# A change to a kernel

A Trainium2 kernel in Tile for eight cores. Each change is traced through the code before it is run; then its result is given, and at the end why.

## The inputs

From the reference program:

~~~python
D_MODEL = 2048
BATCH = 1
SEQ = 512
DEPTH = 1
W_CONV = D_MODEL // 2
CONV_GROUPS = 8
W_MLSTM = D_MODEL - W_CONV
N_HEADS_M = 4
HEAD_DIM_M = W_MLSTM // N_HEADS_M
CONV_WIDTH = 3
CHUNK = 64
D_FF = 5632
LN_EPS = 1e-5
HEAD_NORM_EPS = 1e-6
N_IN = 3 * W_CONV + 4 * W_MLSTM + 2 * N_HEADS_M
kernel_name = "hybrid_shortconv_mlstm_convffn_deepnorm"
_drawn_inputs = setup_float32
def setup_float32(seed: int = 0) -> dict:
    key = jax.random.key(0)
    ks = jax.random.split(key, 16)
    beta = (8 * DEPTH) ** -0.25
    nrm = jax.random.normal
    x = nrm(ks[0], (BATCH, SEQ, D_MODEL), jnp.float32)
    col_scale = jnp.ones((N_IN,), jnp.float32)
    col_scale = col_scale.at[2 * W_CONV:3 * W_CONV].set(beta)
    col_scale = col_scale.at[3 * W_CONV + 2 * W_MLSTM:3 * W_CONV + 3 * W_MLSTM].set(beta)
    w_in = nrm(ks[1], (DEPTH, D_MODEL, N_IN), jnp.float32) * (D_MODEL ** -0.5) * col_scale
    b_i = 0.1 * nrm(ks[2], (DEPTH, N_HEADS_M), jnp.float32)
    b_f = jnp.linspace(3.0, 6.0, N_HEADS_M, dtype=jnp.float32) + 0.1 * nrm(ks[3], (DEPTH, N_HEADS_M), jnp.float32)
    b_gates = jnp.concatenate([b_i, b_f], axis=-1)
    w_sc_conv = nrm(ks[4], (DEPTH, CONV_WIDTH, W_CONV), jnp.float32) * (CONV_WIDTH ** -0.5)
    mh_gain = 1.0 + 0.02 * nrm(ks[5], (DEPTH, W_MLSTM), jnp.float32)
    w_out = nrm(ks[6], (DEPTH, D_MODEL, D_MODEL), jnp.float32) * (D_MODEL ** -0.5) * beta
    ln1_g = 1.0 + 0.02 * nrm(ks[7], (DEPTH, D_MODEL), jnp.float32)
    ln1_b = 0.02 * nrm(ks[8], (DEPTH, D_MODEL), jnp.float32)
    w_up = nrm(ks[9], (DEPTH, D_MODEL, 2 * D_FF), jnp.float32) * (D_MODEL ** -0.5)
    w_ffn_conv = nrm(ks[10], (DEPTH, CONV_WIDTH, 2 * D_FF), jnp.float32) * (CONV_WIDTH ** -0.5)
    b_ffn_conv = 0.02 * nrm(ks[11], (DEPTH, 2 * D_FF), jnp.float32)
    w_down = nrm(ks[12], (DEPTH, D_FF, D_MODEL), jnp.float32) * (D_FF ** -0.5) * beta
    ln2_g = 1.0 + 0.02 * nrm(ks[13], (DEPTH, D_MODEL), jnp.float32)
    ln2_b = 0.02 * nrm(ks[14], (DEPTH, D_MODEL), jnp.float32)
    return {"x": x, "w_in": w_in, "b_gates": b_gates, "w_sc_conv": w_sc_conv,
            "mh_gain": mh_gain, "w_out": w_out, "ln1_g": ln1_g, "ln1_b": ln1_b,
            "w_up": w_up, "w_ffn_conv": w_ffn_conv, "b_ffn_conv": b_ffn_conv,
            "w_down": w_down, "ln2_g": ln2_g, "ln2_b": ln2_b}
def setup_float32(seed=0):
    import zlib
    import numpy as np
    out = dict(_drawn_inputs(seed))
    spreads = {}
    factors = {'mh_gain': 21.367,
     'ln1_g': 2.709,
     'ln1_b': 2.721,
     'b_ffn_conv': 6.774,
     'ln2_g': 7.7,
     'ln2_b': 7.74}
    for name, (base, spread) in spreads.items():
        noise = np.random.default_rng([zlib.crc32(name.encode()), seed]).standard_normal(out[name].shape)
        drawn = base * np.exp(spread * noise) if base else spread * noise
        out[name] = __import__('jax').numpy.asarray(drawn.astype(out[name].dtype))
    for name, factor in factors.items():
        out[name] = (out[name] * factor).astype(out[name].dtype)
    return out
def setup_inputs():
    return {k: jnp.asarray(v).astype(jnp.bfloat16) for k, v in setup_float32(0).items()}
~~~

## The kernel

This version passes the check below. Lines that stand in the diff are not repeated here, as marked.

~~~python
from concourse import bass, mybir
from concourse.libnrt import (
    PhysicalAddress,
    TRN2_NUM_CORES_PER_NODE,
    get_dma_mask_from_physical,
    logical_to_physical_core_id,
)
S = 512
D = 2048
FF = 5632
ALPHA = 2.0 ** 0.25
LN_EPS = 1e-5
HN_EPS = 1e-6
GROUPS = [list(range(8))]
NODE = TRN2_NUM_CORES_PER_NODE
def input_shard_spec():
    c = ("core_a", "core_b", "hbm")
    p = ("hbm", "core_a", "core_b")
    return {
        "x": (None, None, "hbm"),
        "w_in": (None, "hbm", None),
        "w_out": (None, None, p),
        "w_down": (None, None, p),
        "w_sc_conv": (None, None, c),
        "mh_gain": (None, c),
        "ln2_g": (None, p),
        "ln2_b": (None, p),
    }
def _col(r):
    return 4 * (r % 2) + r // 2
def _partners(node_id_4):
    phys = [logical_to_physical_core_id(lg, node_id_4, trn_type="TRN2") for lg in range(NODE)]
    out = {}
    for lg, p in enumerate(phys):
        q = phys[lg ^ 1]
        out[p] = (q, get_dma_mask_from_physical(p, q))
    return out
def kernel(tc, ins, outs):
    nc = tc.nc
    bf = mybir.dt.bfloat16
    f32 = mybir.dt.float32
    A = mybir.ActivationFunctionType
    M = mybir.AluOpType
    E = mybir.EngineType
    ds = bass.ds
    pid = nc.partition_id()
    x, w_in, w_up, w_dn, w_out = ins["x"], ins["w_in"], ins["w_up"], ins["w_down"], ins["w_out"]
    same = _partners(0) == _partners(1)
    ctxs = []
    def enter(c):
        v = c.__enter__()
        ctxs.append(c)
# ... lines 53 to 59 stand in the diff
    wua = P.tile([128, 2, 8, 2, CA], bf, name="wua")
    wub = P.tile([128, 2, 8, 2, 704 - CA], bf, name="wub")
    wuh = P.tile([128, 2, 8, 2, 64], bf, name="wuh")
    zg = [P.tile([128, 8, S], bf, name=f"zg{j}") for j in range(2)]
    prm = P.tile([128, 128], bf, name="prm")
    prb = P.tile([64, 128], bf, name="prb")
    pe_ = P.tile([128, 36], f32, name="pe_")
    pf = P.tile([128, 44], f32, name="pf")
    gb = P.tile([128, 16, 2], bf, name="gb")
    own = P.tile([128, 2, 2], f32, name="own")
    idb = P.tile([128, 128], bf, name="idb")
    idf = P.tile([128, 128], f32, name="idf")
    onesf = P.tile([128, 128], f32, name="onesf")
    triu = P.tile([128, 128], f32, name="triu")
    mhalf = P.tile([128, 4], f32, name="mhalf")
    l2g = P.tile([128, 256], bf, name="l2g")
    l2b = P.tile([128, 256], bf, name="l2b")
    zb = P.tile([128, 2, S], bf, name="zb")
    x1a = P.tile([128, 2, S], bf, name="x1a")
    rbc = P.tile([128, S], f32, name="rbc")
    nbc = P.tile([128, S], f32, name="nbc")
    GB = P.tile([128, 11, 2], f32, name="GB")
    stg = P.tile([128, 8, 8], f32, name="stg")
    junk = P.tile([1, 4], f32, name="junk")
    early_cm = tc.sbuf_pool(name="early", bufs=1)
    EP = early_cm.__enter__()
    w1_cm = tc.sbuf_pool(name="wk1", bufs=2)
    W = w1_cm.__enter__()
    xT = EP.tile([128, 8, S], bf, name="xT")
    wo = EP.tile([128, 16, 256], bf, name="wo")
    ycv = EP.tile([128, 8, S], bf, name="ycv")
    yml = EP.tile([128, 8, S], bf, name="yml")
    sqk = EP.tile([128, 4, S], bf, name="sqk")
    rqk = EP.tile([128, 4, S], bf, name="rqk")
    mqk = EP.tile([128, 4, S], bf, name="mqk")
    sgt = EP.tile([128, 4, 8], f32, name="sgt")
    rgt = EP.tile([128, 4, 8], f32, name="rgt")
    sv = EP.tile([128, 2, S], bf, name="sv")
    rv = EP.tile([128, 2, S], bf, name="rv")
    sx = [EP.tile([128, S], bf, name=f"sx{i}") for i in range(4)]
    rx = [EP.tile([128, S], bf, name=f"rx{i}") for i in range(4)]
    vall = EP.tile([128, 2, 4, 128], bf, name="vall")
    onesb = EP.tile([128, 1], bf, name="onesb")
    win = EP.tile([128, 8, 7, 256], bf, name="win")
    wg = EP.tile([128, 8, 8], bf, name="wg")
    warm = EP.tile([128, S], bf, name="warm")
    head = pid // 2
    par = pid % 2
    enter(tc.manual_schedule())
    nc.vector.memset(warm[:], 0.0)
    wir = w_in[0, :, 0:7168].rearrange("(k p) (j c) -> p k j c", p=128, j=7)
    def load_win(k0, kn, j, e=nc.sync):
        e.dma_start(out=win[:, k0:k0 + kn, j, :], in_=wir[:, k0:k0 + kn, j, ds(head * 256, 256)])
    ahead = nc.scalar.partition_id() // 2
    for k in range(8):
        nc.sync.dma_start_transpose(out=xT[:, k, :], in_=x[0, :, k * 128:(k + 1) * 128])
        nc.scalar.dma_start(out=win[:, k, 3:6, :], in_=wir[:, k, 3:6, ds(ahead * 256, 256)])
    nc.gpsimd.dma_start(out=wg[:], in_=w_in[0, :, 7168:7176].rearrange("(k p) c -> p k c", p=128))
    nc.vector.memset(onesf[:], 1.0)
    nc.gpsimd.affine_select(out=idf[:], in_=onesf[:], pattern=[[1, 128]], compare_op=M.is_equal,
                            fill=0.0, base=0, channel_multiplier=-1)
    nc.gpsimd.affine_select(out=triu[:], in_=onesf[:], pattern=[[1, 128]], compare_op=M.is_ge,
                            fill=0.0, base=0, channel_multiplier=-1)
    bgt = P.tile([128, 8], bf, name="bgt")
    bg = P.tile([128, 2], f32, name="bg")
    nc.gpsimd.dma_start(out=bgt[:], in_=ins["b_gates"][0:1, :].broadcast_to([128, 8]))
    nc.gpsimd.dma_start(out=prb[0:3, :], in_=ins["w_sc_conv"][0])
    nc.gpsimd.dma_start(out=prb[3:4, :], in_=ins["mh_gain"][0:1, :])
    nc.gpsimd.dma_start(out=prb[4:20, :], in_=ins["ln1_g"][0].rearrange("(j c) -> j c", c=128))
    nc.gpsimd.dma_start(out=prb[20:36, :], in_=ins["ln1_b"][0].rearrange("(j c) -> j c", c=128))
    wfc, bfc = ins["w_ffn_conv"], ins["b_ffn_conv"]
    nc.gpsimd.memset(prm[:], 0.0)
    q = nc.gpsimd
    for h, base in ((0, 0), (1, FF)):
        for t in range(3):
            q.dma_start(out=prm[h * 15 + t * 5:h * 15 + t * 5 + 5, :],
                        in_=wfc[0, t, ds(pid * 704 + base, 640)].rearrange("(j c) -> j c", c=128))
        q.dma_start(out=prm[30:33, h * 64:h * 64 + 64], in_=wfc[0, :, ds(pid * 704 + base + 640, 64)])
        q.dma_start(out=prm[33 + 5 * h:38 + 5 * h, :],
                    in_=bfc[0, ds(pid * 704 + base, 640)].rearrange("(j c) -> j c", c=128))
        q.dma_start(out=prm[43:44, h * 64:h * 64 + 64], in_=bfc[0:1, ds(pid * 704 + base + 640, 64)])
    q.dma_start(out=l2g[:], in_=ins["ln2_g"][0:1, :].broadcast_to([128, 256]))
    q.dma_start(out=l2b[:], in_=ins["ln2_b"][0:1, :].broadcast_to([128, 256]))
    nc.vector.memset(mhalf[:], -0.5)
    nc.vector.memset(onesb[:], 1.0)
# ... lines 145 to 154 stand in the diff
    for k in range(0, 16, 2):
        nc.sync.dma_start(out=wo[:, k:k + 2, :], in_=wor[:, k:k + 2, :])
    wur = w_up[0].rearrange("(h r j p) f -> p j r h f", h=2, r=4, j=2, p=128)
    def load_up(t, c0, cn, j, st_):
        for r in range(0, 8, st_):
            for h, base in ((0, 0), (1, FF)):
                src = wur[:, j, r // 2, :, :] if st_ == 2 else wur[:, j, r // 2, r % 2:r % 2 + 1, :]
                nc.sync.dma_start(out=t[:, j, r:r + st_, h, :], in_=src[:, :, ds(pid * 704 + base + c0, cn)])
    load_up(wua, 0, CA, 0, 2)
    load_up(wua, 0, CA, 1, 2)
    load_up(wub, CA, 704 - CA, 0, 1)
    cc_cm = tc.collective(replica_groups=GROUPS,
                          shared_outs=[ycv[:], yml[:], zg[0][:], zg[1][:], stg[:], rgt[:], rqk[:], rv[:], rx[0][:], rx[1][:], rx[2][:], rx[3][:]], sems=12)
    g1t = [mm_tile() for _ in range(6)]
    gp = PT.tile([128, 4, 8], f32, name="tp", tag="tp")
    def p1(i, k):
        j, h = 3 + i // 2, i % 2
        nc.tensor.matmul(g1t[i][:], lhsT=win[:, k, j, h * 128:(h + 1) * 128], rhs=xT[:, k, :], start=(k == 0), stop=(k == 7))
    def p1g(k):
        for b in range(4):
            nc.tensor.matmul(gp[:, b, :], lhsT=xT[:, k, b * 128:(b + 1) * 128], rhs=wg[:, k, :],
                             start=False, stop=(k == 7 and b == 3))
    nc.tensor.matmul(gp[:].rearrange("p b c -> p (b c)"), lhsT=warm[:, 0:128], rhs=warm[:, 0:32], start=True, stop=False)
    KM = 5
    for k in range(KM):
        for i in range(6):
            p1(i, k)
        if k > 0:
            p1g(k - 1)
    for k in range(KM, 8):
        p1(0, k)
    for k in range(KM - 1, 8):
        p1g(k)
    for i in range(1, 6):
        for k in range(KM, 8):
            p1(i, k)
    nc.vector.tensor_copy(sgt[:], gp[:])
    nc.scalar.mul(sqk[:, 0, :], g1t[0][:], 1.0 / 16.0)
    nc.scalar.mul(sqk[:, 1, :], g1t[1][:], 1.0 / 16.0)
# ... lines 194 to 206 stand in the diff
    xdone = W.tile([128, 8], bf, name="xdone", bufs=1)
    nc.gpsimd.tensor_copy(xdone[:], xT[:, :, 0])
    cc = cc_cm.__enter__()
    sems = cc.sems
    npeer = bin(_partners(0)[0][1]).count("1")
    def pair_send(dst_ap, src, sem):
        for arm in tc.SwitchCoreId([E.Pool], n=NODE if same else 4 * NODE):
            dst, mask = _partners(arm.node_id_4 & 1)[arm.pa.phys]
            pa = PhysicalAddress.from_phys(dst)
            cc.remote_dma(dst_ap, src, remote_sem=sem, pid=pa.pnc, routing_id=pa.rid, dma_engine_mask=mask)
        cc.wait_inc(sem, npeer, acquire=[dst_ap])
    xo = W.tile([128, 2, S], bf, name="xo", bufs=1)
    nc.gpsimd.tensor_copy(xo[:], xT[:, ds(head * 2, 2), :])
    pair_send(rgt[:], sgt[:], sems[0])
    gs = W.tile([128, 4, 8], f32, name="gs", bufs=1)
    nc.vector.tensor_copy(bg[:, 0:1], bgt[:, ds(head, 1)])
    nc.vector.tensor_scalar(bg[:, 1:2], bgt[:, ds(head + 4, 1)], -1.0, None, op0=M.mult)
    nc.vector.tensor_tensor(gs[:], sgt[:], rgt[:], op=M.add)
    nc.vector.tensor_copy(sv[:, 1, :], g1t[5][:])
    pair_send(rqk[:], sqk[:], sems[1])
    pair_send(rv[:], sv[:], sems[2])
    sp_ = W.tile([128, 4], f32, name="sp_", bufs=1)
# ... lines 229 to 261 stand in the diff
        nc.gpsimd.tensor_copy(own[:, 0, :], pe_[:, ds(4 + 8 * par + 2 * head, 2)])
        nc.gpsimd.tensor_copy(own[:, 1, :], pe_[:, ds(20 + 8 * par + 2 * head, 2)])
    ch = W.tile([128, S + 2], bf, name="ch", bufs=1)
    nc.gpsimd.memset(ch[:, 0:2], 0.0)
# ... lines 266 to 279 stand in the diff
    for b in range(4):
        n = S - 128 * b
        Dm = W.tile([128, n], f32, name=f"Dm{b}", bufs=1)
        nc.scalar.activation(Dm[:, 0:n], Mb[:, b * 128:S], A.Exp, bias=acol[:, b:b + 1], scale=-1.0)
        nc.gpsimd.affine_select(out=Dm[:, 0:128], in_=Dm[:, 0:128], pattern=[[1, 128]], compare_op=M.is_ge,
                                fill=0.0, base=0, channel_multiplier=-1)
        Dms.append(Dm)
    mx = W.tile([128, 4, 128], f32, name="mx", tag="fa", bufs=3)
# ... lines 288 to 294 stand in the diff
      for b in range(4):
# ... lines 296 to 304 stand in the diff
            for s in range(b + 1):
                nc.tensor.matmul(npz.rearrange("p (h e) -> p h e", h=2), lhsT=ST[s][:, (b - s) * 128:(b - s + 1) * 128],
                                 rhs=vall[:, :, s, :], start=(s == 0), stop=(s == b))
# ... lines 308 to 316 stand in the diff
        st = W.tile([128, n], bf, name=f"st{b}", bufs=1)
        nc.vector.tensor_tensor(st[:, 0:n], spo[b], Dms[b][:, 0:n], op=M.mult)
        ST.append(st)
    for j in range(2):
        nc.gpsimd.tensor_scalar(xg[:, j, :], xo[:, j, :], own[:, 0, j:j + 1], ALPHA, op0=M.mult, op1=M.mult)
    mc = W.tile([128, 4], f32, name="mc", bufs=1)
    nc.vector.tensor_reduce(mc[:], mx[:], axis=mybir.AxisListType.X, op=M.add)
    nc.vector.tensor_tensor(mc[:], nF[:], mc[:], op=M.subtract)
# ... lines 325 to 348 stand in the diff
    nc.vector.reciprocal(dn_[:, 1], dn_[:, 0])
    nc.vector.tensor_tensor(dn_[:, 2], mv[:, :, 1], dn_[:, 1], op=M.mult)
# ... lines 351 to 363 stand in the diff
                                dn_[:, 3, b:b + 1], op0=M.subtract, op1=M.mult)
    htp = PT.tile([128, S], bf, name="tp", tag="tp")
# ... lines 366 to 375 stand in the diff
        for r in range(8):
            nc.tensor.matmul(zp[j][:], lhsT=wo[:, 8 * half + r, j * 128:(j + 1) * 128], rhs=src[:, r, :],
                             start=(half == 0 and r == 0), stop=(half == 1 and r == 7))
    def w_mm(out, i, j, r, rhs, start, stop):
        if i < 10:
            c = (i // 2) * 128
            w = wua[:, j, r, i % 2, c:c + 128] if c < CA else wub[:, j, r, i % 2, c - CA:c - CA + 128]
# ... lines 383 to 398 stand in the diff
    nc.vector.tensor_scalar(hgs[:], htp[:], hg2[:], None, op0=M.mult)
    ymm = W.tile([128, S], bf, name="ymm", bufs=1)
# ... lines 401 to 407 stand in the diff
        if j:
            zmm(1, 0, ycv)
        zmm(j, 1, yml)
        nc.vector.scalar_tensor_tensor(zs[j][:], zp[j][:], own[:, 0, j:j + 1], xg[:, j, :], op0=M.mult, op1=M.add)
        cc.remote_dma_broadcast_einops(zg[j][:], zs[j][:], remote_sem=sems[9 + j], repeat="R p f -> S p R f")
        cc.wait_inc(sems[9 + j], 16, acquire=[zg[j][:]])
        nc.vector.scalar_tensor_tensor(zb[:, j, :], xo[:, j, :], ALPHA, zp[j][:], op0=M.mult, op1=M.add)
# ... lines 415 to 420 stand in the diff
                src = sq[j][:] if o else zb[:, j, :]
                nc.tensor.matmul(stp[:, b, o:o + 1], lhsT=src[:, b * 128:(b + 1) * 128], rhs=onesb[:],
                                 start=(j == 0), stop=(j == 1))
    sts = W.tile([128, 8], f32, name="sts", bufs=1)
# ... lines 425 to 430 stand in the diff
    L_cm = tc.sbuf_pool(name="late", bufs=1)
    L = L_cm.__enter__()
    w2_cm = tc.sbuf_pool(name="wk2", bufs=2)
    W = w2_cm.__enter__()
    hg = [L.tile([128, 8, S], bf, name=f"hg{i}") for i in range(5)]
    wd = L.tile([128, 8, 5, 256], bf, name="wd")
    wdh = L.tile([128, 4, 256], bf, name="wdh")
    hh = L.tile([128, 8, S], bf, name="hh")
    st2g = L.tile([128, 4, 8, 6], f32, name="st2g")
    yog = [L.tile([128, 8, 256], bf, name=f"yog{b}") for b in range(4)]
    cc_cm = tc.collective(replica_groups=GROUPS,
                          shared_outs=[t[:] for t in hg] + [hh[0:64], st2g[:]] + [t[:] for t in yog], sems=14)
    wdr = w_dn[0].rearrange("(r f) c -> f r c", r=8)
    for h in range(2):
        nc.sync.dma_start(out=wdh[64 * h:64 * h + 64], in_=wdr[640:704].rearrange("f (r h) c -> f h r c", h=2)[:, h])
# ... lines 446 to 465 stand in the diff
    tot = W.tile([128, 4, 2], f32, name="tot", bufs=1)
    nc.vector.tensor_reduce(tot[:].rearrange("p b o -> p (b o)"), stg[:].rearrange("p r c -> p c r"),
                            axis=mybir.AxisListType.X, op=M.add)
# ... lines 469 to 493 stand in the diff
    for u in ub:
        nc.gpsimd.memset(u[:, 0:2], 0.0)
    accs = {}
    nbs = {}
    us = {}
    cnt = [0]
    def tap(i):
        return [pf[:, t * 5 + i // 2 + 15 * (i % 2):][:, 0:1] if i < 10 else pf[:, 30 + t:31 + t] for t in range(3)]
    def nbias(i):
        nb = W.tile([128, S], bf, name="nb", bufs=3)
        nc.gpsimd.tensor_scalar(nb[:], nbc[:], GB[:, i, 0:1], GB[:, i, 1:2], op0=M.mult, op1=M.add)
        nbs[i] = nb
    def s1(i):
        tt = W.tile([128, S], bf, name="tt")
        nc.vector.tensor_tensor(tt[:], ups[i][:], rbc[:], op=M.mult)
        u = ub[cnt[0] % 3]
        cnt[0] += 1
        nc.vector.tensor_tensor(u[:, 2:S + 2], tt[:], nbs[i][:], op=M.add)
        bc = pf[:, 33 + 5 * (i % 2) + i // 2:][:, 0:1] if i < 10 else pf[:, 43:44]
        a0 = W.tile([128, S], bf, name="a0")
        nc.scalar.activation(a0[:], u[:, 2:S + 2], A.Identity, scale=tap(i)[2], bias=bc)
        b1 = W.tile([128, S], bf, name="b1")
        nc.scalar.activation(b1[:], u[:, 1:S + 1], A.Copy, scale=tap(i)[1])
        us[i] = (u, a0, b1)
    def s3(i):
        u, a0, b1 = us[i]
        a1 = W.tile([128, S], bf, name="a1")
        nc.vector.tensor_tensor(a1[:], b1[:], a0[:], op=M.add)
        a2 = W.tile([128, S], bf, name="a2", bufs=4)
        nc.vector.scalar_tensor_tensor(a2[:], u[:, 0:S], tap(i)[0], a1[:], op0=M.mult, op1=M.add)
        accs[i] = a2
    sgs = {}
    def g1(i):
        sg = W.tile([128, S], bf, name="sg")
        if i == 10:
            nc.scalar.activation(sg[0:64, :], accs[10][64:128, :], A.Silu)
        else:
            nc.scalar.activation(sg[:], accs[i][:], A.Silu)
        sgs[i] = sg
    def g2(i):
        h = W.tile([128, S], bf, name="h")
        if i == 10:
            nc.vector.tensor_tensor(h[0:64, :], sgs[i][0:64, :], accs[10][0:64, :], op=M.mult)
            cc.remote_dma_broadcast_einops(hh[0:64], h[0:64, :], remote_sem=sems[5], repeat="R p f -> S p R f")
            cc.wait_inc(sems[5], 16, acquire=[hh[0:64]])
            hv = hh[:].rearrange("p (r h) f -> p h r f", h=2)
            nc.sync.dma_start(out=hv[64:128, 0], in_=hv[0:64, 1])
        else:
            jt = i // 2
            nc.vector.tensor_tensor(h[:], sgs[i][:], accs[i - 1][:], op=M.mult)
            cc.remote_dma_broadcast_einops(hg[jt][:], h[:], remote_sem=sems[jt], repeat="R p f -> S p R f")
            cc.wait_inc(sems[jt], 16, acquire=[hg[jt][:]])
    xt = [W.tile([128, S], f32, name=f"xt{j}", bufs=1) for j in range(2)]
    rq = []
    for j in range(2):
        rq += [lambda j=j: nc.gpsimd.tensor_tensor(xt[j][:], zb[:, j, :], rbc[:], op=M.mult),
# ... lines 550 to 557 stand in the diff
    def tail_(i):
        s3(i)
        if i % 2 or i == 10:
            g1(i)
        elif i % 2 == 0:
            g2(i + 1)
# ... lines 564 to 572 stand in the diff
        s1(i)
        for m_ in {2: (), 3: (4, 5)}.get(n_, (n_ + 2,)):
            if m_ < len(seq):
                nbias(seq[m_])
        if prev is not None and prev != 9:
            tail_(prev)
        if prev == 5:
            g2(10)
        for _ in range(2):
            if n_ >= 3 and rq:
                rq.pop(0)()
        if i == 9:
            tail_(9)
    tail_(8)
    dps = [mm_tile() for _ in range(4)]
    def dn_res(b):
        for j in range(2):
            nc.tensor.matmul(dps[b][:, j * 128:(j + 1) * 128], lhsT=x1a[:, j, b * 128:(b + 1) * 128], rhs=idb[:],
                             start=False, stop=False)
    def dn(b, jt, last=False):
        for r in range(8):
            if jt == 5:
                if r % 2 == 0:
                    nc.tensor.matmul(dps[b][:, 0:256], lhsT=hh[:, r, b * 128:(b + 1) * 128], rhs=wdh[:, r // 2, :],
                                     start=False, stop=False)
            else:
                nc.tensor.matmul(dps[b][:, 0:256], lhsT=hg[jt][:, r, b * 128:(b + 1) * 128], rhs=wd[:, r, jt, :],
                                 start=(jt == 0 and r == 0), stop=(last and r == 7))
    def fin_a(b):
        bs = W.tile([128, 6], f32, name="bs2")
        nc.vector.bn_stats(bs[:], dps[b][:, 0:256])
        cc.remote_dma_broadcast_einops(st2g[:, b], bs[:], remote_sem=sems[6 + b], repeat="R p f -> S p R f")
        cc.wait_inc(sems[6 + b], 16, acquire=[st2g[:, b]])
    def fin_b(b):
        mv = W.tile([128, 2], f32, name="mv2")
        nc.vector.bn_aggr(mv[:], st2g[:, b].rearrange("p r c -> p (r c)"))
        v = W.tile([128, 1], f32, name="v3")
        nc.vector.tensor_scalar(v[:], mv[:, 1:2], LN_EPS, None, op0=M.add)
        nc.gpsimd.tensor_tensor(v[:], v[:], mhalf[:, 0:1], op=M.pow)
        y = W.tile([128, 256], f32, name="yo1")
        nc.vector.scalar_tensor_tensor(y[:], dps[b][:, 0:256], mv[:, 0:1], l2g[:], op0=M.subtract, op1=M.mult)
        yo = W.tile([128, 256], bf, name="yo")
        nc.vector.scalar_tensor_tensor(yo[:], y[:], v[:], l2b[:], op0=M.mult, op1=M.add)
        cc.remote_dma_broadcast_einops(yog[b][:], yo[:], remote_sem=sems[10 + b], repeat="R p f -> S p R f")
        cc.wait_inc(sems[10 + b], 16, acquire=[yog[b][:]])
        for h in range(2):
            nc.sync.dma_start(out=outs[0][0, b * 128:(b + 1) * 128, h * 1024:(h + 1) * 1024].rearrange("p (r c) -> p r c", r=4),
                              in_=yog[b][:, h::2])
    for b in (0, 1):
        dn(b, 0)
        dn_res(b)
        for jt in (5, 1, 2, 3):
            dn(b, jt)
    dn(0, 4, True)
    fin_a(0)
    dn(1, 4, True)
    fin_a(1)
    fin_b(0)
    fin_b(1)
    for b in (2, 3):
        dn(b, 0)
        dn_res(b)
        for jt in (5, 1, 2, 3):
            dn(b, jt)
        dn(b, 4, True)
        fin_a(b)
        fin_b(b)
    cc_cm.__exit__(None, None, None)
    w2_cm.__exit__(None, None, None)
    L_cm.__exit__(None, None, None)
    for c in reversed(ctxs):
        c.__exit__(None, None, None)
~~~

## The check

Each version is built for the chip and then run in the instruction-level simulator with its race detector on. The run must end, and the outputs must be finite and agree with the reference within bounds. A version can fail by a data race, a semaphore race, a deadlock, NaN or inf, wrong values, a read of memory that it has not written, or a refusal by the build. The simulator fills memory that was never written with NaN and refuses most reads of bytes that still belong to an earlier tile. Tile gives a tile its slot at its first write; tiles of one tag take their slots in the order in which the code first writes them, while other ready work may be reordered; a deadlock over slots is found when the kernel is built.

## Change 1, to the kernel above

~~~diff
--- before.py
+++ after.py
@@ -53,7 +53,8 @@
         return v
     P = enter(tc.sbuf_pool(name="per", bufs=1))
     PS = enter(tc.psum_pool(name="ps", bufs=6))
-    PT = enter(tc.psum_pool(name="pt", bufs=2))
+    PT = enter(tc.psum_pool(name="pt", bufs=1))
+    PG = enter(tc.psum_pool(name="pg", bufs=1))
     def mm_tile():
         return PS.tile([128, 512], f32, name="mm", tag="mm")
     CA = 256
@@ -145,10 +146,17 @@
     nc.vector.memset(junk[:], 0.0)
     nc.scalar.activation(junk[:, 0:1], junk[:, 0:1], A.Softplus)
     nc.vector.tensor_copy(idb[:], idf[:])
+    sel16 = P.tile([16, 8, 128], bf, name="sel16")
+    sel12 = P.tile([12, 4, 128], bf, name="sel12")
+    def idcol(n, c0, m):
+        return idb[0:n, c0:c0 + m].unsqueeze(2).to_broadcast([n, m, 128])
+    nc.vector.tensor_tensor(sel16[:], idcol(16, 0, 8), idcol(16, 8, 8), op=M.add)
+    nc.vector.tensor_tensor(sel12[:], idcol(12, 0, 4), idcol(12, 4, 4), op=M.add)
+    nc.vector.tensor_tensor(sel12[:], sel12[:], idcol(12, 8, 4), op=M.add)
     wt = PS.tile([128, S], f32, name="mm", tag="mm")
     for _ in range(6):
         nc.tensor.matmul(wt[:], lhsT=warm[:, 0:128], rhs=warm[:], start=True, stop=True)
-    for j in (2, 1, 0, 6):
+    for j in (6, 2, 1, 0):
         for k in range(0, 8, 2):
             load_win(k, 2, j)
     wor = w_out[0].rearrange("(k p) c -> p k c", p=128)
@@ -194,13 +202,13 @@
     nc.vector.tensor_copy(sqk[:, 2, :], g1t[2][:])
     nc.vector.tensor_copy(sqk[:, 3, :], g1t[3][:])
     nc.scalar.copy(sv[:, 0, :], g1t[4][:])
-    def proj(j, i, mine, mids={}, t=None):
+    def proj(j, i, mine, mids={}, t=None, more=False):
         t = t or mm_tile()
         for k in range(8):
             if k in mids:
                 mids[k]()
             off = par * 128 if mine else (1 - par) * 128
-            nc.tensor.matmul(t[:], lhsT=win[:, k, j, ds(off, 128)], rhs=xT[:, k, :], start=(k == 0), stop=(k == 7))
+            nc.tensor.matmul(t[:], lhsT=win[:, k, j, ds(off, 128)], rhs=xT[:, k, :], start=(k == 0), stop=(k == 7 and not more))
         if not mine:
             nc.scalar.copy(sx[i][:], t[:])
         return t
@@ -229,33 +237,41 @@
     pre = W.tile([128, 4], f32, name="pre", bufs=1)
     acol = W.tile([128, 4], f32, name="acol", bufs=1)
     nF = W.tile([128, 4], f32, name="nF", bufs=1)
-    dga = W.tile([128, 4, 128], f32, name="dga", bufs=1)
+    a3 = W.tile([128, 3, 4], bf, name="a3", bufs=1)
+    a3T = W.tile([12, 128], bf, name="a3T", bufs=1)
+    ar = W.tile([128, 4], f32, name="ar", bufs=1)
     Mb = W.tile([128, S], f32, name="Mb", bufs=1)
     nc.scalar.activation(sp_[:], gs[:, :, ds(head + 4, 1)].rearrange("p b o -> p (b o)"), A.Softplus, scale=-1.0, bias=bg[:, 1:2])
     nc.scalar.activation(junk[:, 0:1], junk[:, 0:1], A.Exp)
     nc.vector.memset(pre[:, 0:1], 0.0)
     nc.vector.tensor_tensor_scan(pre[:, 1:4], sp_[:, 0:3], sp_[:, 0:3], 0.0, op0=M.add, op1=M.bypass)
-    Fp = PT.tile([128, 4], f32, name="tp", tag="tp")
-    vtp = PT.tile([128, 2, S], bf, name="tp", tag="tp")
     vT = W.tile([128, 2, S], bf, name="vT", bufs=1)
+    def mid_T():
+        tp = PT.tile([12, 128], bf, name="tp", tag="tp")
+        nc.tensor.transpose(tp[:], a3[:].rearrange("p t b -> p (t b)"), idb[:])
+        nc.scalar.copy(a3T[:], tp[:])
     def mid_F():
+        Fp = PT.tile([128, 4], f32, name="tp", tag="tp")
         nc.tensor.matmul(Fp[:], lhsT=triu[:], rhs=sp_[:], start=True, stop=False)
         nc.tensor.matmul(Fp[:], lhsT=onesf[:], rhs=pre[:], start=False, stop=True)
         nc.vector.scalar_tensor_tensor(acol[:], gs[:, :, ds(head, 1)].rearrange("p b o -> p (b o)"), bg[:, 0:1], Fp[:],
                                        op0=M.add, op1=M.add)
-        for b in range(4):
-            nc.vector.tensor_scalar(dga[:, b, :], idf[:], acol[:, b:b + 1], None, op0=M.mult)
         nc.vector.tensor_copy(nF[:], Fp[:])
+        nc.vector.tensor_copy(a3[:, 0], acol[:])
+        nc.vector.tensor_tensor(ar[:], acol[:], a3[:, 0], op=M.subtract)
+        nc.vector.tensor_copy(a3[:, 1], ar[:])
+        nc.vector.tensor_tensor(a3[:, 2], ar[:], a3[:, 1], op=M.subtract)
         nc.vector.tensor_tensor(mqk[:], sqk[:], rqk[:], op=M.add)
         nc.vector.tensor_tensor(vT[:, 0:1], sv[:, ds(par, 1)], rv[:, ds(par, 1)], op=M.add)
         nc.vector.tensor_tensor(vT[:, 1:2], sv[:, ds(1 - par, 1)], rv[:, ds(1 - par, 1)], op=M.add)
     def mid_v():
+        vtp = PT.tile([128, 2, S], bf, name="tp", tag="tp")
         for h in range(2):
             for b in range(4):
                 nc.tensor.transpose(vtp[:, h, b * 128:(b + 1) * 128], vT[:, h, b * 128:(b + 1) * 128], idb[:])
         nc.vector.tensor_copy(vall[:], vtp[:].rearrange("p h (b e) -> p h b e", b=4))
-    ptp = PT.tile([128, 36], bf, name="tp", tag="tp")
     def mid_p():
+        ptp = PT.tile([128, 36], bf, name="tp", tag="tp")
         nc.tensor.transpose(ptp[:], prb[0:36, :], idb[0:36, 0:36])
         nc.scalar.copy(pe_[:], ptp[:])
         nc.gpsimd.tensor_copy(gb[:].rearrange("p k two -> p two k"), pe_[:, 4:36].rearrange("p (two k) -> p two k", two=2))
@@ -266,14 +282,14 @@
     chs = W.tile([128, S], bf, name="chs", bufs=1)
     proj(6, 3, False)
     pair_send(rx[3][:], sx[3][:], sems[7])
-    proj(2, 0, False, {0: mid_F, 4: mid_p})
+    proj(2, 0, False, {0: mid_F})
     cht = mm_tile()
     abp = mm_tile()
     def mid_ab():
         for b in range(4):
-            nc.tensor.matmul(abp[:, b * 128:(b + 1) * 128], lhsT=onesf[:], rhs=dga[:, b, :], start=True, stop=True)
-        nc.vector.tensor_tensor_scan(Mb[:], abp[:], dga[:].rearrange("p b c -> p (b c)"), 0.0, op0=M.max, op1=M.bypass)
-    chp = proj(2, 0, True, {2: mid_ab}, cht)
+            nc.tensor.matmul(abp[:, b * 128:(b + 1) * 128], lhsT=sel12[:, b, :], rhs=a3T[:], start=True, stop=True)
+        nc.vector.tensor_tensor_scan(Mb[:], abp[:], warm[:], 0.0, op0=M.max, op1=M.bypass)
+    chp = proj(2, 0, True, {0: mid_T, 3: mid_ab, 6: mid_p}, cht)
     pair_send(rx[0][:], sx[0][:], sems[3])
     nc.vector.tensor_tensor(chs[:], chp[:], rx[0][:], op=M.add)
     Dms = []
@@ -288,7 +304,7 @@
     emn = W.tile([128, 4], f32, name="emn", bufs=1)
     nc.gpsimd.tensor_tensor(mx[:], Mb[:].rearrange("p (b c) -> p b c", b=4), idf[:].unsqueeze(1).to_broadcast([128, 4, 128]), op=M.mult)
     xg = W.tile([128, 2, S], f32, name="xg", bufs=1)
-    cct = [mm_tile(), mm_tile()]
+    ccx = mm_tile()
     sps = [mm_tile(), mm_tile(), mm_tile()]
     spo = [sps[0][:, 0:512], sps[1][:, 0:384], sps[2][:, 0:256], sps[2][:, 256:384]]
     def mid_sc():
@@ -296,9 +312,9 @@
         for h in range(2):
             nc.tensor.matmul(spo[b], lhsT=mqk[:, 2 + h, b * 128:(b + 1) * 128], rhs=mqk[:, h, b * 128:S], start=(h == 0), stop=(h == 1))
     hn = W.tile([128, 4, 128], bf, name="hn", bufs=1)
-    dnp = PT.tile([128, 4], f32, name="tp", tag="tp")
     mv = W.tile([128, 4, 2], f32, name="mv", bufs=1)
-    nps = []
+    cco = mm_tile()
+    nps = [mm_tile(), mm_tile()]
     def mid_num():
         for b in range(4):
             npz = nps[b // 2][:, (b % 2) * 256:(b % 2) * 256 + 256]
@@ -308,9 +324,13 @@
             for s in range(b + 1):
                 nc.tensor.matmul(dnp[:, b:b + 1], lhsT=ST[s][:, (b - s) * 128:(b - s + 1) * 128], rhs=onesb[:],
                                  start=(s == 0), stop=(s == b))
-    proj(1, 1, False, {0: mid_v, 4: mid_sc}, cct[0])
-    ccp = proj(1, 1, True, {}, cct[1])
+    proj(1, 1, False, {0: mid_v, 4: mid_sc}, ccx)
     pair_send(rx[1][:], sx[1][:], sems[4])
+    def bn_():
+        for b in range(4):
+            bs = W.tile([128, 6], f32, name="bs")
+            nc.vector.bn_stats(bs[:], nps[b // 2][:, (b % 2) * 256:(b % 2) * 256 + 256])
+            nc.vector.bn_aggr(mv[:, b, :], bs[:])
     ST = []
     for b in range(4):
         n = S - 128 * b
@@ -325,24 +345,20 @@
     nc.scalar.activation(emn[:], mc[:], A.Exp)
     hg2 = W.tile([128, 1], f32, name="hg2", bufs=1)
     nc.vector.tensor_scalar(hg2[:], pe_[:, 3:4], 0.5, None, op0=M.mult)
+    dnp = PT.tile([128, 4], f32, name="tp", tag="tp")
+    ccp = proj(1, 1, True, {4: mid_num}, cco)
+    bn_()
     chc = W.tile([128, S], bf, name="chc", bufs=1)
     nc.vector.tensor_tensor(chc[:], ccp[:], rx[1][:], op=M.add)
     nc.vector.tensor_tensor(ch[:, 2:S + 2], chc[:], chs[:], op=M.mult)
     t0 = W.tile([128, S], f32, name="t0", tag="fa", bufs=3)
     t1 = W.tile([128, S], f32, name="t1", tag="fa", bufs=3)
-    nc.scalar.activation(t0[:], ch[:, 2:S + 2], A.Copy, scale=pe_[:, 2:3])
-    nc.vector.scalar_tensor_tensor(t1[:], ch[:, 1:S + 1], pe_[:, 1:2], t0[:], op0=M.mult, op1=M.add)
-    nc.vector.scalar_tensor_tensor(t0[:], ch[:, 0:S], pe_[:, 0:1], t1[:], op0=M.mult, op1=M.add)
     cbt = [mm_tile(), mm_tile()]
     ot = mm_tile()
-    nps += [mm_tile(), mm_tile()]
-    proj(0, 2, False, {4: mid_num}, cbt[0])
-    cbp = proj(0, 2, True, {}, cbt[1])
+    nc.scalar.activation(t0[:], ch[:, 2:S + 2], A.Copy, scale=pe_[:, 2:3])
+    proj(0, 2, False, {}, cbt[0])
+    cbp = proj(0, 2, True, {}, cbt[1], True)
     pair_send(rx[2][:], sx[2][:], sems[5])
-    for b in range(4):
-        bs = W.tile([128, 6], f32, name="bs")
-        nc.vector.bn_stats(bs[:], nps[b // 2][:, (b % 2) * 256:(b % 2) * 256 + 256])
-        nc.vector.bn_aggr(mv[:, b, :], bs[:])
     dn_ = W.tile([128, 4, 4], f32, name="dn", bufs=1)
     nc.vector.scalar_tensor_tensor(dn_[:, 1], dnp[:], -1.0, emn[:], op0=M.mult, op1=M.max)
     nc.vector.tensor_tensor(dn_[:, 0], dnp[:], dn_[:, 1], op=M.max)
@@ -351,13 +367,17 @@
     nc.vector.tensor_tensor(dn_[:, 2], dn_[:, 2], dn_[:, 1], op=M.mult)
     nc.vector.tensor_scalar(dn_[:, 2], dn_[:, 2], HN_EPS, None, op0=M.add)
     nc.gpsimd.tensor_tensor(dn_[:, 3], dn_[:, 2], mhalf[:], op=M.pow)
+    tb = W.tile([128, S], bf, name="tb", bufs=1)
+    nc.vector.scalar_tensor_tensor(t1[:], ch[:, 1:S + 1], pe_[:, 1:2], t0[:], op0=M.mult, op1=M.add)
+    nc.vector.scalar_tensor_tensor(tb[:], ch[:, 0:S], pe_[:, 0:1], t1[:], op0=M.mult, op1=M.add)
     ymine = W.tile([128, S], bf, name="ymine", bufs=1)
-    cbs = W.tile([128, S], f32, name="cbs", bufs=1)
-    nc.vector.tensor_tensor(cbs[:], cbp[:], rx[2][:], op=M.add)
-    nc.vector.tensor_tensor(ymine[:], cbs[:], t0[:], op=M.mult)
-    cc.remote_dma_broadcast_einops(ycv[:], ymine[:], remote_sem=sems[6], repeat="R p f -> S p R f")
-    cc.wait_inc(sems[6], 16, acquire=[ycv[:]])
-    op_ = proj(6, 3, True, {}, ot)
+    def mid_cb():
+        nc.tensor.matmul(cbp[:], lhsT=idb[:], rhs=rx[2][:], start=False, stop=True)
+        nc.vector.tensor_tensor(ymine[:], cbp[:], tb[:], op=M.mult)
+        cc.remote_dma_broadcast_einops(ycv[:], ymine[:], remote_sem=sems[6], repeat="R p f -> S p R f")
+        cc.wait_inc(sems[6], 16, acquire=[ycv[:]])
+    op_ = proj(6, 3, True, {6: mid_cb}, ot, True)
+    nc.tensor.matmul(op_[:], lhsT=idb[:], rhs=rx[3][:], start=False, stop=True)
     nc.vector.tensor_tensor(dn_[:, 3], dn_[:, 3], dn_[:, 1], op=M.mult)
     for b in range(4):
         nc.vector.tensor_scalar(hn[:, b, :], nps[b // 2][:, (b % 2) * 256:(b % 2) * 256 + 128], mv[:, b, 0:1],
@@ -366,10 +386,8 @@
     def mid_h():
         for b in range(4):
             nc.tensor.transpose(htp[:, b * 128:(b + 1) * 128], hn[:, b, :], idb[:])
-    os_ = W.tile([128, S], f32, name="os_", bufs=1)
-    nc.vector.tensor_tensor(os_[:], op_[:], rx[3][:], op=M.add)
     th = W.tile([128, S], f32, name="th", tag="fa", bufs=3)
-    nc.scalar.activation(th[:], os_[:], A.Tanh, scale=0.5)
+    nc.scalar.activation(th[:], op_[:], A.Tanh, scale=0.5)
     nc.scalar.activation(junk[:, 1:2], junk[:, 1:2], A.Silu)
     zp = [mm_tile(), mm_tile()]
     def zmm(j, half, src):
@@ -383,16 +401,19 @@
             nc.tensor.matmul(out, lhsT=w, rhs=rhs, start=start, stop=stop)
         else:
             nc.tensor.matmul(out, lhsT=wuh[:, j, r].rearrange("p h c -> p (h c)"), rhs=rhs, start=start, stop=stop)
-    gbp = PS.tile([128, 11, 2], f32, name="mm", tag="mm")
+    gbp = PG.tile([128, 11, 2], f32, name="gbp")
     gbw = mm_tile()
     def gb_mm(i, js=(0, 1)):
         for j in js:
             for r in range(8):
-                w_mm(gbp[:, i, :], i, j, r, gb[:, 2 * _col(r) + j, :], j == 0 and r == 0, j == 1 and r == 7)
+                w_mm(gbp[:, i, :], i, j, r, gb[:, 2 * _col(r) + j, :], j == js[0] and r == 0, j == js[-1] and r == 7)
     mid_h()
     for i in range(4):
         gb_mm(i)
-    for _ in range(4):
+    for i in range(4, 10):
+        gb_mm(i, (0,))
+    nc.scalar.copy(GB[:, 0:10, :], gbp[:, 0:10, :])
+    for _ in range(2):
         nc.tensor.matmul(gbw[:], lhsT=xT[:, 0, 0:128], rhs=xT[:, 1, :], start=True, stop=True)
     zmm(0, 0, ycv)
     hgs = W.tile([128, S], f32, name="hgs", tag="fa", bufs=3)
@@ -401,7 +422,6 @@
     nc.vector.scalar_tensor_tensor(ymm[:], th[:], 1.0, hgs[:], op0=M.add, op1=M.mult)
     cc.remote_dma_broadcast_einops(yml[:], ymm[:], remote_sem=sems[8], repeat="R p f -> S p R f")
     cc.wait_inc(sems[8], 16, acquire=[yml[:]])
-    stp = PT.tile([128, 4, 2], f32, name="tp", tag="tp")
     zs = [W.tile([128, S], bf, name=f"zs{j}", bufs=1) for j in range(2)]
     sq = [W.tile([128, S], bf, name=f"sq{j}", bufs=1) for j in range(2)]
     for j in range(2):
@@ -415,6 +435,20 @@
         nc.scalar.activation(sq[j][:], zb[:, j, :], A.Square)
     nc.vector.memset(wub[:, 1, 0, :, 0:1], 0.0)
     load_up(wub, CA, 704 - CA, 1, 1)
+    ups = {}
+    gq = [(gi, j, r) for gi in (5, 4, 7, 6, 9, 8, 10) for j in range(0 if gi == 10 else 1, 2) for r in range(8)]
+    def up_mm(i, js=(0, 1), ng=0):
+        for j in js:
+            for r in range(8):
+                w_mm(ups[i][:], i, j, r, zg[j][:, r, :], j == 0 and r == 0, j == 1 and r == 7)
+                for _ in range(ng):
+                    if gq:
+                        gi, gj, gr = gq.pop(0)
+                        w_mm(gbp[:, gi, :], gi, gj, gr, gb[:, 2 * _col(gr) + gj, :], gr == 0 and (gi < 10 or gj == 0), gr == 7 and gj == 1)
+    for i in (1, 0):
+        ups[i] = mm_tile()
+        up_mm(i, (0,))
+    stp = PT.tile([128, 4, 2], f32, name="tp", tag="tp")
     for b in range(4):
         for o in range(2):
             for j in range(2):
@@ -425,6 +459,9 @@
     nc.vector.tensor_copy(sts[:], stp[:].rearrange("p b o -> p (b o)"))
     cc.remote_dma_broadcast_einops(stg[:], sts[:], remote_sem=sems[11], repeat="R p f -> S p R f")
     cc.wait_inc(sems[11], 16, acquire=[stg[:]])
+    for i in (3, 2):
+        ups[i] = mm_tile()
+        up_mm(i, (0,))
     cc_cm.__exit__(None, None, None)
     w1_cm.__exit__(None, None, None)
     early_cm.__exit__(None, None, None)
@@ -446,20 +483,6 @@
     for j in range(5):
         for r in range(0, 8, 4):
             nc.sync.dma_start(out=wd[:, r:r + 4, j, :], in_=wdr[j * 128:(j + 1) * 128, r:r + 4])
-    ups = {}
-    gq = [(gi, j, r) for gi in (10, 5, 4, 7, 6, 9, 8) for j in range(2) for r in range(8)]
-    def up_mm(i, js=(0, 1), ng=0):
-        for j in js:
-            for r in range(8):
-                w_mm(ups[i][:], i, j, r, zg[j][:, r, :], j == 0 and r == 0, j == 1 and r == 7)
-                for _ in range(ng):
-                    if gq:
-                        gi, gj, gr = gq.pop(0)
-                        w_mm(gbp[:, gi, :], gi, gj, gr, gb[:, 2 * _col(gr) + gj, :], gj == 0 and gr == 0, gj == 1 and gr == 7)
-    for i in (1, 0, 3, 2):
-        ups[i] = mm_tile()
-        up_mm(i, (0,))
-    nc.scalar.copy(GB[:, 0:4, :], gbp[:, 0:4, :])
     ptq = PT.tile([128, 44], bf, name="tp", tag="tp")
     nc.tensor.transpose(ptq[:], prm[0:44, :], idb[0:44, 0:44])
     nc.scalar.copy(pf[:], ptq[:])
@@ -469,25 +492,33 @@
     mu = W.tile([128, 4], f32, name="mu", bufs=1)
     v1 = W.tile([128, 4], f32, name="v1", bufs=1)
     v2 = W.tile([128, 4], f32, name="v2", bufs=1)
-    rs = W.tile([128, 4, 2], f32, name="rs", bufs=1)
+    rs = W.tile([128, 2, 4], f32, name="rs", bufs=1)
     nc.vector.tensor_scalar(mu[:], tot[:, :, 0], 1.0 / D, None, op0=M.mult)
     nc.vector.tensor_tensor(v1[:], mu[:], mu[:], op=M.mult)
     nc.vector.scalar_tensor_tensor(v2[:], tot[:, :, 1], 1.0 / D, v1[:], op0=M.mult, op1=M.subtract)
     nc.vector.tensor_scalar(v2[:], v2[:], 0.0, LN_EPS, op0=M.max, op1=M.add)
-    nc.gpsimd.tensor_tensor(rs[:, :, 0], v2[:], mhalf[:], op=M.pow)
-    nc.vector.scalar_tensor_tensor(rs[:, :, 1], mu[:], -1.0, rs[:, :, 0], op0=M.mult, op1=M.mult)
-    dgs = {}
-    for o in range(2):
-        for b in range(4):
-            dg = W.tile([128, 128], f32, name="dg", bufs=8)
-            nc.vector.tensor_scalar(dg[:], idf[:], rs[:, b, o:o + 1], None, op0=M.mult)
-            dgs[b, o] = dg
+    nc.gpsimd.tensor_tensor(rs[:, 0], v2[:], mhalf[:], op=M.pow)
+    nc.vector.scalar_tensor_tensor(rs[:, 1], mu[:], -1.0, rs[:, 0], op0=M.mult, op1=M.mult)
+    r2 = W.tile([128, 2, 8], bf, name="r2", bufs=1)
+    r2T = W.tile([16, 128], bf, name="r2T", bufs=1)
+    rsf = rs[:].rearrange("p o b -> p (o b)")
+    nc.vector.tensor_copy(r2[:, 0], rsf)
+    nc.vector.tensor_tensor(r2[:, 1], rsf, r2[:, 0], op=M.subtract)
+    for j in range(2):
+        nc.vector.tensor_copy(wuh[:, j], wub[:, j, :, :, 640 - CA:704 - CA])
     up_mm(1, (1,))
-    for o, t in ((0, rbc), (1, nbc)):
+    tpr = PT.tile([16, 128], bf, name="tp", tag="tp")
+    nc.tensor.transpose(tpr[:], r2[:].rearrange("p t c -> p (t c)"), idb[:])
+    nc.scalar.copy(r2T[:], tpr[:])
+    def bcast(o, t):
         bp = PT.tile([128, S], f32, name="tp", tag="tp")
         for b in range(4):
-            nc.tensor.matmul(bp[:, b * 128:(b + 1) * 128], lhsT=onesf[:], rhs=dgs[b, o][:], start=True, stop=True)
+            nc.tensor.matmul(bp[:, b * 128:(b + 1) * 128], lhsT=sel16[:, o * 4 + b, :], rhs=r2T[:], start=True, stop=True)
         nc.scalar.copy(t[:], bp[:])
+    up_mm(0, (1,), 3)
+    bcast(0, rbc)
+    up_mm(3, (1,), 3)
+    bcast(1, nbc)
     cc = cc_cm.__enter__()
     sems = cc.sems
     ub = [L.tile([128, S + 2], bf, name=f"u{i}") for i in range(3)]
@@ -550,8 +581,6 @@
                lambda j=j: nc.gpsimd.tensor_tensor(xt[j][:], xt[j][:], nbc[:], op=M.add),
                lambda j=j: nc.gpsimd.tensor_scalar(xt[j][:], xt[j][:], own[:, 0, j:j + 1], own[:, 1, j:j + 1], op0=M.mult, op1=M.add),
                lambda j=j: nc.gpsimd.tensor_scalar(x1a[:, j, :], xt[j][:], ALPHA, None, op0=M.mult)]
-    for j in range(2):
-        nc.vector.tensor_copy(wuh[:, j], wub[:, j, :, :, 640 - CA:704 - CA])
     seq = (1, 0, 3, 2, 10, 5, 4, 7, 6, 9, 8)
     nbias(1)
     nbias(0)
@@ -564,9 +593,11 @@
     for n_, i in enumerate(seq):
         prev = seq[n_ - 1] if n_ else None
         if 0 < n_ < 4:
-            up_mm(i, (1,), 5)
             if n_ == 3:
-                nc.scalar.copy(GB[:, 4:11, :], gbp[:, 4:11, :])
+                up_mm(i, (1,), 3)
+            if n_ == 3:
+                nc.vector.tensor_tensor(GB[:, 4:10, :], GB[:, 4:10, :], gbp[:, 4:10, :], op=M.add)
+                nc.scalar.copy(GB[:, 10, :], gbp[:, 10, :])
         elif n_ >= 4:
             ups[i] = mm_tile()
             up_mm(i)
~~~

### Trace

1. Hunks in order.
 - PSUM: PT goes from two slots to one, and PG is added with one.
 - `sel16` and `sel12` are built from `idb`; the `win` load order changes.
 - `proj` gains `more`, which leaves its group open.
 - The gate section drops `dga` for `a3`, `a3T`, `ar`. Fp, vtp and ptp are created inside the mids, and mid_T is new.
 - mid_p moves to k=6 of the second `proj(2, 0)`, with mid_ab at k=3.
 - `nps`, `dnp`, `bn_` and mid_num move to `proj(1, 1, True)`.
 - The conv result becomes bf16 `tb`. `rx[2]` and `rx[3]` are added on TensorE, replacing `cbs` and `os_`.
 - `gbp` moves to PG, with partial sums for i=4..9. The `ups` matmuls move before the first collective's exit.
 - `dgs` is replaced by `r2`, `r2T` and `bcast`. The `wuh` copy moves up, and the `GB` update is split.

2. PSUM banks: 6 + 1 + 1 = 8, and the Trainium skill's PSUM page gives eight. The largest tiles are `[128, 512]` f32 and vtp `[128, 2, 512]` bf16, 2048 bytes each, one bank. This fits.

3. Can one PT slot deadlock? First writes in code order: gp, Fp, tp (mid_T), ptp, vtp, dnp, htp, stp, ptq, tpr, bp, bp.
 - gp is freed by `tensor_copy(sgt[:], gp[:])`, before the sends that Fp's inputs need.
 - Fp is read by acol and nF on VectorE; mid_T needs `a3` from the same chain anyway.
 - tp is freed by `nc.scalar.copy(a3T[:], tp[:])`, which mid_ab at k=3 also needs before ptp at k=6.
 - ptp is freed by `nc.scalar.copy(pe_[:], ptp[:])`.
 - vtp is freed by the vall copy. Ahead of it on VectorE stands `chs`, waiting for `rx[0]`; the peer's send needs its `sx[0]`, copied earlier, and stands on Pool behind mid_p's copies, which wait for `pe_` and not for vtp.
 - dnp is read twice in the `dn_` chain, ahead of `hn`, which htp's transposes need.
 - htp is read by `hgs`; stp comes after the zg exchange, downstream of `ymm`.
 - The last four are each freed by one ScalarE copy.
 Every release precedes its successor's need, so there is no cycle.

4. Can the six mm slots deadlock? The order is `wt`, six g1t, proj(6), proj(2) theirs, cht, abp, ccx, sps0-2, cco, nps0-1, cbt0-1, ot, then gbw and the two zp, then ups 1, 0, 3, 2.
 At nps0, cco and at most the three sps are live besides ccx; ccx goes by `sx[1]`. The sps go by the ST multiplies, which precede `bn_` on VectorE and wait on nothing from mid_num. cco is freed by `chc` after `bn_`, and `bn_` needs only mid_num.
 With nps0-1, cbt0-1 and ot live there are five; cbt0 goes by the `sx[2]` copy, cbt1 by `ymine`, and nps by `hn`. The two zp are freed by `zs` and `zb`, ahead of ups. At the end, ups[10] comes after `s1(1)` has freed a slot. No cycle forms.

5. Are the selector matmuls correct? `idcol(12, c0, 4)` gives [12, 4, 128] with value 1 where k = c0+b. Three terms make sel12[k, b, m] = 1 for k in {b, 4+b, 8+b}. `a3` flattens to column t*4+b, so a3T row 4t+b holds part t. For b=0 the rows are 0, 4, 8; for b=3 they are 3, 7, 11. The output is acol in three bf16 parts, near fp32 precision. `ar` is acol minus part 0, and part 2 is `ar` minus part 1, so the residuals are right.
 The transpose takes bf16 [128, 12] into bf16 [12, 128], 128 elements a row, even and contiguous.
 For `sel16`, k is c or 8+c, with c = o*4+b; `rs` is now `[128, 2, 4]`, flattened "(o b)", and agrees. Two bf16 parts carry about 16 bits, ample for rbc and nbc.

6. The scan reads `warm[:]` in place of `dga`. warm is [128, 512], zeroed at the top, in the early pool still open. With `op1=M.bypass` the second stream does not enter the result. abp is the only PSUM input.

7. Open accumulation groups: `proj(0, 2, True, {}, cbt[1], True)` leaves stop False; mid_cb adds `idb` times `rx[2]` with start=False. Matmuls into ot run between, but ot is another bank, so no `first_mm` clears cbt1's bits. op_ gets `rx[3]` the same way. Both sources are bf16, as is idb, and both pair_sends precede their reads with `acquire=[dst_ap]`. Identity times data is exact.

8. Does mid_cb stall a peer? ymine needs the peer's `sx[2]`, sent before `proj(6, 3, True)`. On Pool the pow of `dn_[:, 3]` precedes the ycv broadcast and its wait of 16; all eight cores reach that send without needing yml. It closes.

9. Tag "fa", three slots: mx, t0, t1, th, hgs. mx is freed by the `mc` reduction, t0 by `t1`, t1 by `tb`. th takes mx's slot, hgs t0's. Each reader precedes.

10. Moved reads of `pe_`, `own`, `gb`: mid_p runs inside the second `proj(2, 0)`, before `xg`, `hg2`, `t0` and gb_mm. dnp is bound before mid_num is called; `nps` is bound too.

11. gbp sums. i=0..3 run both j. For i=4..9, js=(0,) gives start at r=0 and stop at r=7. `GB[:, 0:10]` is then copied. Column 10 is unwritten and not read there.
 gq has 6*8 + 16 = 64 entries. up_mm(0) pops 24 (i = 5, 4, 7), up_mm(3) pops 24 (6, 9, 8), and up_mm(2) at n_ = 3 pops the last 16, all i=10. For i below 10 start is gr==0, overwriting with the j=1 part; i=10 starts only at gj==0. Groups run one after another in this bank, so a cleared bit harms no open group.
 The update adds gbp 4:10 and copies column 10, before `nbias` reads 10 and 5 at n_=3; n_=0 and 1 read only 3 and 2.

12. Weights: wub's j=0 half is loaded before gb_mm(4..9). The j=1 half is loaded by `load_up(wub, CA, 704 - CA, 1, 1)`, ahead of the gq matmuls and of the `wuh` copy, which precedes its first reader, i=10. That load on the sync queue precedes the late-pool loads.

13. Moved `up_mm(i, (0,))`: zg[0] is acquired after `sems[9]`, zg is in the per pool, and the j=1 half closes each group later. Each ups tile has its own bank, so the j=0 sums survive. After the loop: 1, 0, 3 are complete before it and 2 at n_=3; the branch `0 < n_ < 4` repeats none.

14. Space: per grows by 2048 + 1024 bytes. Early work loses dga, cbs and os_, 6144 bytes, and gains about 1.4 KiB; late work loses eight dg of 512 bytes and gains under 0.5 KiB. Both phases shrink.

15. Weighing: no fault was found. `tb` in bf16 adds a rounding to a product that is rounded to bf16 anyway. The riskiest access is the split gbp sum, closed by `GB[:, 4:10, :], gbp[:, 4:10, :], op=M.add` after exactly 64 pops; the single PT slot comes second. The forecast is a pass.

Verdict before the run: it passes the check (chance of passing: 87 in 100).

### Result

The version passed the check.

## Why change 1 passed

A near version read memory that it had not written, or went out of bounds:

~~~text
concourse.bass_interp.WorkerFailure: Worker process crashed during simulation: 1 (exit code 1), 2 (exit code 1), 5 (exit code 1)
Worker 1 raised RuntimeError: Attempt to read data for sbuf tensor wuh_115 (id: 8) accessed memory that's uninitialized
(The other workers' errors are in this exception's `raised`, and on stderr.)
~~~

From that version to this one:

~~~diff
--- before.py
+++ after.py
@@ -437,5 +437,5 @@
     load_up(wub, CA, 704 - CA, 1, 1)
     ups = {}
-    gq = [(gi, j, r) for gi in (10, 5, 4, 7, 6, 9, 8) for j in range(0 if gi == 10 else 1, 2) for r in range(8)]
+    gq = [(gi, j, r) for gi in (5, 4, 7, 6, 9, 8, 10) for j in range(0 if gi == 10 else 1, 2) for r in range(8)]
     def up_mm(i, js=(0, 1), ng=0):
         for j in js:
@@ -505,4 +505,6 @@
     nc.vector.tensor_copy(r2[:, 0], rsf)
     nc.vector.tensor_tensor(r2[:, 1], rsf, r2[:, 0], op=M.subtract)
+    for j in range(2):
+        nc.vector.tensor_copy(wuh[:, j], wub[:, j, :, :, 640 - CA:704 - CA])
     up_mm(1, (1,))
     tpr = PT.tile([16, 128], bf, name="tp", tag="tp")
@@ -580,6 +582,4 @@
                lambda j=j: nc.gpsimd.tensor_scalar(xt[j][:], xt[j][:], own[:, 0, j:j + 1], own[:, 1, j:j + 1], op0=M.mult, op1=M.add),
                lambda j=j: nc.gpsimd.tensor_scalar(x1a[:, j, :], xt[j][:], ALPHA, None, op0=M.mult)]
-    for j in range(2):
-        nc.vector.tensor_copy(wuh[:, j], wub[:, j, :, :, 640 - CA:704 - CA])
     seq = (1, 0, 3, 2, 10, 5, 4, 7, 6, 9, 8)
     nbias(1)
~~~

The easiest place to break is `wuh`, the packed weights that `w_mm` reads only for i=10. `gbp` matmuls are now popped from `gq` inside `up_mm(0, (1,), 3)`, before the loop over `seq`, and they may read `wuh` there.

The near version had (10, 5, 4, 7, 6, 9, 8) in `gq` and copied `wuh` only just before `seq`. With three pops per r, `up_mm(0, (1,), 3)` takes 24 entries, so its first 16 were i=10 and read `wuh` with no write before them in code order. The message names this: `wuh_115` "accessed memory that's uninitialized". The deciding rule, from the code and that message, is that a read written ahead of the only write has no write to wait for.

Here `nc.vector.tensor_copy(wuh[:, j], wub[:, j, :, :, 640 - CA:704 - CA])` stands before `up_mm(1, (1,))`. i=10 also comes last, so pops 49 to 64 fall at `n_ == 3`. By the code either edit alone would put the write first (each alone not run). In the earlier kernel `gq` also began with 10, but its pops came from `up_mm(i, (1,), 5)` inside the loop, after the copy; that placing protected it. The simulator pass settles nothing about the chip.

The trace in hindsight. The forecast was right. Step 12 decided it: the `wuh` copy "precedes its first reader, i=10"; step 11's count of 64 entries, popped 24, 24 and 16, places that reader last and holds on recount. Step 15 ranked the split `gbp` sum riskiest instead, though the near run broke at `wuh`.

One false number, in step 14: early work "gains about 1.4 KiB". `a3`, `a3T`, `ar` and `tb` take 24 + 256 + 16 + 1024 = 1320 bytes, about 1.3 KiB; early still shrinks net. Step 8 also places the `ycv` wait of 16 on Pool after the broadcast; here `cc.wait_inc` only declares the count and itself holds no engine, and later accesses of `ycv` wait for it. Its conclusion stands.

The pass settles the slot-cycle doubts of steps 3 and 4 and, for step 14, that the space fits.

To carry over. When matmuls drawn from a shared queue are issued earlier, count which entries each call pops and check that every operand they read, such as a packed copy of weights, is written earlier in code order.
